# Whole-matrix loads for the expert up weights, with ring slot numbering and landing counts redone

A Trainium2 kernel in raw Bass, reviewed for correctness before it was run.

## The reference

~~~python
import math
import jax, jax.numpy as jnp
from jax import lax
import numpy as np
D_MODEL = 2048
BATCH = 1
SEQ = 256
DEPTH = 1
CHUNK = 64
Q_BLOCK = 128
MIX_WIDTH = D_MODEL
ATTN_WIDTH = MIX_WIDTH // 2
RET_WIDTH = MIX_WIDTH - ATTN_WIDTH
ATTN_HEADS = 8
HEAD_DIM = ATTN_WIDTH // ATTN_HEADS
KV_HEADS = 2
KV_WIDTH = KV_HEADS * HEAD_DIM
IDX_HEADS = 16
IDX_DIM = 64
TOPK_MAX = 256
RET_HEADS = 8
RET_DK = RET_WIDTH // RET_HEADS
RET_DV = RET_WIDTH // RET_HEADS
ROT_BASE = 10000.0
N_GROUPS = 4
EXPERTS_PER_GROUP = 8
N_EXPERTS = N_GROUPS * EXPERTS_PER_GROUP
TOP_EXPERTS = 2
EXPERT_FF = D_MODEL // 4
EPS = 1e-6
IN_SPLITS = (ATTN_WIDTH, KV_WIDTH, KV_WIDTH,
             IDX_HEADS * IDX_DIM, IDX_DIM, IDX_HEADS,
             RET_WIDTH, RET_WIDTH, RET_WIDTH, RET_WIDTH)
IN_WIDTH = sum(IN_SPLITS)
kernel_name = "hybrid_dsa_retention_hmoe"
def rms_norm(x, g):
    xf = x.astype(jnp.float32)
    y = xf * lax.rsqrt(jnp.mean(xf * xf, axis=-1, keepdims=True) + EPS)
    return (y * g.astype(jnp.float32)).astype(x.dtype)
def layer_norm(x, w, b):
    xf = x.astype(jnp.float32)
    mu = jnp.mean(xf, axis=-1, keepdims=True)
    var = jnp.mean(jnp.square(xf - mu), axis=-1, keepdims=True)
    y = (xf - mu) * lax.rsqrt(var + EPS)
    return (y * w.astype(jnp.float32) + b.astype(jnp.float32)).astype(x.dtype)
def split_columns(a, sizes):
    out, start = [], 0
    for s in sizes:
        out.append(a[..., start:start + s])
        start += s
    return out
def rotate(x, pos):
    half = x.shape[-1] // 2
    inv = 1.0 / (ROT_BASE ** jnp.linspace(0.0, 1.0, half, dtype=jnp.float32))
    ang = pos[:, None] * inv[None, :]
    c = jnp.cos(ang)[None, :, None, :]
    s = jnp.sin(ang)[None, :, None, :]
    x1, x2 = x[..., :half], x[..., half:]
    return jnp.concatenate([x1 * c - x2 * s, x1 * s + x2 * c], axis=-1)
def dsa_attention(q, k, v, qi, ki, wi):
    B, S = q.shape[0], q.shape[1]
    topk = min(TOPK_MAX, S // 4)
    nb = S // Q_BLOCK
    key_chunk = jnp.arange(S) // CHUNK
    ki32 = ki.astype(jnp.float32)
    def to_blocks(a):
        return a.reshape((B, nb, Q_BLOCK) + a.shape[2:]).swapaxes(0, 1)
    def block(args):
        qb, qib, wib, start = args
        q_chunk = (start + jnp.arange(Q_BLOCK)) // CHUNK
        visible = key_chunk[None, :] <= q_chunk[:, None]
        dots = jnp.einsum('bthd,bsd->bths', qib.astype(jnp.float32), ki32)
        score = jnp.einsum('bths,bth->bts', jax.nn.relu(dots), wib.astype(jnp.float32))
        score = jnp.where(visible[None], score, -jnp.inf)
        _, idx = lax.top_k(score, topk)
        valid = key_chunk[idx] <= q_chunk[None, :, None]
        ks = jax.vmap(lambda kb, ib: kb[ib])(k, idx)
        vs = jax.vmap(lambda vb, ib: vb[ib])(v, idx)
        qg = qb.reshape(B, Q_BLOCK, KV_HEADS, ATTN_HEADS // KV_HEADS, HEAD_DIM)
        s = jnp.einsum('btgrd,btkgd->btgrk', qg, ks).astype(jnp.float32) * (HEAD_DIM ** -0.5)
        s = jnp.where(valid[:, :, None, None, :], s, -jnp.inf)
        p = jax.nn.softmax(s, axis=-1).astype(v.dtype)
        o = jnp.einsum('btgrk,btkgd->btgrd', p, vs)
        return o.reshape(B, Q_BLOCK, ATTN_WIDTH)
    starts = jnp.arange(nb) * Q_BLOCK
    out = lax.map(block, (to_blocks(q), to_blocks(qi), to_blocks(wi), starts))
    return out.swapaxes(0, 1).reshape(B, S, ATTN_WIDTH)
def retention(q, k, v):
    B, S, H, dk = q.shape
    dv = v.shape[-1]
    nc = S // CHUNK
    log_gamma = jnp.log1p(-jnp.exp2(-5.0 - jnp.arange(H, dtype=jnp.float32)))
    n = jnp.arange(CHUNK, dtype=jnp.float32)
    rel = n[:, None] - n[None, :]
    intra = jnp.where(rel >= 0, jnp.exp(log_gamma[:, None, None] * jnp.maximum(rel, 0.0)), 0.0)
    cross_decay = jnp.exp(log_gamma[:, None] * (n + 1.0))[..., None]
    state_decay = jnp.exp(log_gamma[:, None] * (CHUNK - 1.0 - n))[..., None]
    chunk_decay = jnp.exp(log_gamma * CHUNK)[:, None, None]
    def to_chunks(a):
        return a.reshape(B, nc, CHUNK, H, a.shape[-1]).transpose(1, 0, 3, 2, 4)
    def step(R, inp):
        qc, kc, vc = inp
        inner = jnp.einsum('bhnd,bhmd->bhnm', qc, kc) * intra
        o = jnp.einsum('bhnm,bhme->bhne', inner, vc) + jnp.einsum('bhnd,bhde->bhne', qc, R) * cross_decay
        R = R * chunk_decay + jnp.einsum('bhmd,bhme->bhde', kc * state_decay, vc)
        return R, o
    R0 = jnp.zeros((B, H, dk, dv), jnp.float32)
    _, o = lax.scan(step, R0, (to_chunks(q), to_chunks(k), to_chunks(v)))
    return o.transpose(1, 0, 3, 2, 4).reshape(B, S, H, dv)
def hier_moe(h, w_group, w_router, w1, w3, w2):
    B, S, D = h.shape
    hf = h.reshape(B * S, D)
    h32 = hf.astype(jnp.float32)
    g_logits = h32 @ w_group.astype(jnp.float32)
    g_prob = jax.nn.softmax(g_logits, axis=-1)
    g_sel = jnp.argmax(g_logits, axis=-1)
    g_gate = jnp.take_along_axis(g_prob, g_sel[:, None], axis=-1)
    e_logits = jnp.einsum('nd,gde->nge', h32, w_router.astype(jnp.float32))
    e_logits = jnp.take_along_axis(e_logits, g_sel[:, None, None], axis=1)[:, 0]
    top_v, top_i = lax.top_k(e_logits, TOP_EXPERTS)
    top_w = jax.nn.softmax(top_v, axis=-1) * g_gate
    expert_id = g_sel[:, None] * EXPERTS_PER_GROUP + top_i
    comb = jnp.sum(jax.nn.one_hot(expert_id, N_EXPERTS, dtype=jnp.float32) * top_w[..., None], axis=1)
    a = jnp.einsum('nd,edf->nef', hf, w1)
    b = jnp.einsum('nd,edf->nef', hf, w3)
    y = jnp.einsum('nef,efd->nd', jax.nn.silu(a) * b * comb[..., None].astype(h.dtype), w2)
    return y.reshape(B, S, D)
def setup_inputs(seed: int = 0) -> dict:
    key = jax.random.key(seed)
    ks = jax.random.split(key, 16)
    f32 = jnp.float32
    def nrm(k, shape, fan_in):
        return jax.random.normal(k, shape, f32) * (fan_in ** -0.5)
    def gain(k, shape):
        return 1.0 + 0.01 * jax.random.normal(k, shape, f32)
    return {
        "x": jax.random.normal(ks[0], (BATCH, SEQ, D_MODEL), f32),
        "norm1_g": gain(ks[1], (DEPTH, D_MODEL)),
        "w_in": nrm(ks[2], (DEPTH, D_MODEL, IN_WIDTH), D_MODEL),
        "q_norm_g": gain(ks[3], (DEPTH, HEAD_DIM)),
        "k_norm_g": gain(ks[4], (DEPTH, HEAD_DIM)),
        "idx_k_ln_w": gain(ks[5], (DEPTH, IDX_DIM)),
        "idx_k_ln_b": 0.01 * jax.random.normal(ks[6], (DEPTH, IDX_DIM), f32),
        "ret_norm_g": gain(ks[7], (DEPTH, RET_WIDTH)),
        "w_out": nrm(ks[8], (DEPTH, MIX_WIDTH, D_MODEL), MIX_WIDTH),
        "norm2_g": gain(ks[9], (DEPTH, D_MODEL)),
        "w_group": nrm(ks[10], (DEPTH, D_MODEL, N_GROUPS), D_MODEL),
        "w_router": nrm(ks[11], (DEPTH, N_GROUPS, D_MODEL, EXPERTS_PER_GROUP), D_MODEL),
        "w1": nrm(ks[12], (DEPTH, N_EXPERTS, D_MODEL, EXPERT_FF), D_MODEL),
        "w3": nrm(ks[13], (DEPTH, N_EXPERTS, D_MODEL, EXPERT_FF), D_MODEL),
        "w2": nrm(ks[14], (DEPTH, N_EXPERTS, EXPERT_FF, D_MODEL), EXPERT_FF),
    }
def reference(x, norm1_g, w_in, q_norm_g, k_norm_g, idx_k_ln_w, idx_k_ln_b, ret_norm_g,
              w_out, norm2_g, w_group, w_router, w1, w3, w2):
    B, S, _ = x.shape
    pos = jnp.arange(S, dtype=jnp.float32)
    idx_w_scale = (IDX_HEADS ** -0.5) * (IDX_DIM ** -0.5)
    for l in range(DEPTH):
        h = rms_norm(x, norm1_g[l])
        proj = h @ w_in[l]
        aq, ak, av, iq, ik, iw, rq, rk, rv, rg = split_columns(proj, IN_SPLITS)
        aq = rms_norm(aq.reshape(B, S, ATTN_HEADS, HEAD_DIM), q_norm_g[l])
        ak = rms_norm(ak.reshape(B, S, KV_HEADS, HEAD_DIM), k_norm_g[l])
        av = av.reshape(B, S, KV_HEADS, HEAD_DIM)
        iq = iq.reshape(B, S, IDX_HEADS, IDX_DIM)
        ik = layer_norm(ik, idx_k_ln_w[l], idx_k_ln_b[l])
        iw = iw * idx_w_scale
        attn_out = dsa_attention(aq, ak, av, iq, ik, iw)
        rq = rotate(rq.reshape(B, S, RET_HEADS, RET_DK).astype(jnp.float32), pos)
        rk = rotate(rk.reshape(B, S, RET_HEADS, RET_DK).astype(jnp.float32), pos) * (RET_DK ** -0.5)
        rv = rv.reshape(B, S, RET_HEADS, RET_DV).astype(jnp.float32)
        ret = retention(rq, rk, rv)
        ret = rms_norm(ret, ret_norm_g[l].reshape(RET_HEADS, RET_DV)).reshape(B, S, RET_WIDTH)
        ret_out = (jax.nn.silu(rg.astype(jnp.float32)) * ret).astype(x.dtype)
        mixed = jnp.concatenate([attn_out.astype(x.dtype), ret_out], axis=-1) @ w_out[l]
        x = x + mixed
        x = x + hier_moe(rms_norm(x, norm2_g[l]), w_group[l], w_router[l], w1[l], w3[l], w2[l])
    return x
_drawn_inputs = setup_inputs
def setup_inputs(seed=0):
    import zlib
    import numpy as np
    out = dict(_drawn_inputs(seed))
    spreads = {}
    factors = {'q_norm_g': 5.297,
     'k_norm_g': 6.074,
     'idx_k_ln_b': 4.309,
     'ret_norm_g': 4.447,
     'norm2_g': 3.047}
    for name, (base, spread) in spreads.items():
        noise = np.random.default_rng([zlib.crc32(name.encode()), seed]).standard_normal(out[name].shape)
        drawn = base * np.exp(spread * noise) if base else spread * noise
        out[name] = __import__('jax').numpy.asarray(drawn.astype(out[name].dtype))
    for name, factor in factors.items():
        out[name] = (out[name] * factor).astype(out[name].dtype)
    return out
~~~

## The kernel before

This version passed the check below.

Parts that the change does not touch are left out, as marked.

~~~python
import math
from contextlib import ExitStack
import numpy as np
import concourse.bass as bass
from concourse import mybir
F32 = mybir.dt.float32
F32R = mybir.dt.float32r
I32 = mybir.dt.int32
U32 = mybir.dt.uint32
ALU = mybir.AluOpType
ACT = mybir.ActivationFunctionType
AX = mybir.AxisListType.X
P = 128
SEQ, D = 256, 2048
TH = SEQ // P
C = D // P
CHUNK = 64
HEADS, HD, KV = 8, 128, 2
IH, ID = 16, 64
TOPK = min(256, SEQ // 4)
GROUPS, PER_GROUP = 4, 8
EXPERTS, FF = 32, 512
J = FF // P
EPS = 1e-6
IN_WIDTH = 1024 + 256 + 256 + 1024 + 64 + 16 + 4 * 1024
AQ, AK, AV, IQ, IK, IW, RQ, RK, RV, RG = 0, 1024, 1280, 1536, 2560, 2624, 2640, 3664, 4688, 5712
NB = 512
IN_BLOCKS = ([(IQ, NB), (IQ + NB, 304), (IQ + NB + 304, 288)] + [(AQ, NB), (AQ + NB, NB), (AK, NB)]
             + [(RQ + i * NB, NB) for i in range(8)])
BLOCKS = len(IN_BLOCKS)
SLOTS = 32
TEAM = P // SLOTS
PAIRS = TEAM // 2
WIDE = FF // 2
TEAMS = EXPERTS // TEAM
PASSES = SEQ // SLOTS
SENT, HIDDEN, OFF = -3.0e38, -1.0e38, -1.0e30
BLOCK_UNITS = 8
UNITS_IN = BLOCK_UNITS * BLOCKS
OUT_BLOCKS = D // NB
OUT_ORDER = ([(nb, e) for half in range(2) for nb in range(2) for e in range(4 * half, 4 * half + 4)]
             + [(nb, e) for nb in range(2, OUT_BLOCKS) for e in range(BLOCK_UNITS)])
UNITS = UNITS_IN + len(OUT_ORDER)
FLAT_FREE = 65
OUT_DONE = [UNITS_IN + OUT_ORDER.index((nb, BLOCK_UNITS - 1)) + 1 for nb in range(OUT_BLOCKS)]
RAW = 4
SPLIT = 4
X_PARTS = 4
X_COLS = D // X_PARTS
RING, EXTRA = 8, 3
UP_CHUNKS, DOWN_CHUNKS = 4 * TEAM, 2 * TEAM
TEAM_CHUNKS = UP_CHUNKS + DOWN_CHUNKS
LAST_GROUP = TEAM_CHUNKS - TEAM
LAST_PIECES = [(0, 0, 4), (1, 0, 2), (1, 2, 2)]
STORES = [(0, 2), (2, 1), (3, 1)]
IDENT, BEFORE, ONES, COS, SIN, REL, IOTA = 0, 128, 256, 384, 512, 640, 896
GID = IOTA + SEQ + 8
CONSTS = GID + EXPERTS
SSQ, RSTD, QKS, QKR, MU, VAR, M8, NEG, SUM, RCP, RETS, RETR, EPS_AT, SSQ2, RSTD2, SLOT_RSTD = (
    0, 2, 4, 24, 44, 48, 52, 68, 84, 100, 116, 132, 148, 150, 158, 160)
LOG_GAMMA = [math.log1p(-2.0 ** (-5 - h)) for h in range(HEADS)]
def chunk_slot(k):
    return (k - EXTRA) % RING
def chunk_landed(k):
    return 16 * ((k - EXTRA) // RING + 1)
def build(nc, x, norm1_g, w_in, q_norm_g, k_norm_g, idx_k_ln_w, idx_k_ln_b, ret_norm_g, w_out,
          norm2_g, w_group, w_router, w1, w3, w2, consts, out):
    ctx = ExitStack()
    with ctx:
        def sb(name, shape, dt=F32):
            return ctx.enter_context(nc.sbuf_tensor(name, shape, dt))
        def sem(name):
            return ctx.enter_context(nc.semaphore(name))
        base = (nc.sbuf_base + 31) // 32 * 32
        ring = sb("ring", [P, RING, 4096])
        def under_ring(name, at, n, dt=F32, parts=P):
            return nc.alloc_sbuf_tensor_at(name, [parts, n], dt, offset=base + 4 * at)
        FLAT = TH * IN_WIDTH
        flat = under_ring("flat", 0, FLAT)
        idx_buf = under_ring("idx_buf", FLAT, 2048)
        p_t0 = under_ring("p_t0", FLAT + 2048, 512)
        g_rows = under_ring("g_rows", FLAT + 2048, P, parts=C)
        raw_buf = under_ring("raw_buf", 4 * 4096, RAW * 2048)
        zT_half = [under_ring(f"zT_half{i}", (6 + i) * 4096, 4096, F32R) for i in range(2)]
        side = (nc.sbuf_base + 31) // 32 * 32
        side_buf = sb("side_buf", [P, 8192])
        w_hi, w_lo = (nc.alloc_sbuf_tensor_at(name, [P, 4096], F32R, offset=side + i * 4 * 4096)
                      for i, name in enumerate(("w_hi", "w_lo")))
        half_buf = sb("half_buf", [P, 2048])
        spare = [nc.alloc_sbuf_tensor_at(f"spare{i}", [P, 4096], F32, offset=side + 4 * (2048 + 4096 * i))
                 for i in range(2)]
        side_t = (nc.sbuf_base + 31) // 32 * 32
        p_t1 = sb("p_t1", [P, 512])
        gr_rows = nc.alloc_sbuf_tensor_at("gr_rows", [HEADS, P], F32, offset=side_t)
        route = nc.alloc_sbuf_tensor_at("route", [P, 512], F32, offset=side_t)
        xs = sb("xs", [P, TH, D])
        buf_a = sb("buf_a", [P, 4096])
        const = sb("const", [P, CONSTS])
        st = sb("st", [P, 162])
        flag = sb("flag", [P, 1], I32)
        idx8 = sb("idx8", [P, TH, 2, 8], U32)
        gr_col = sb("gr_col", [P, HEADS])
        g_col = sb("g_col", [P, C])
        g2_col = sb("g2_col", [P, C])
        g2_gate = sb("g2_gate", [P, C])
        ps = ctx.enter_context(nc.psum_tensor("ps", [P, 8, 512], F32))
        proj = flat[:, :].rearrange("p (t n) -> p t n", t=TH)
        ident = const[:, IDENT:IDENT + P]
        before = const[:, BEFORE:BEFORE + P]
        ones = const[:, ONES:ONES + P]
        iota32 = const[:, IOTA:IOTA + EXPERTS]
        iota1 = const[:, IOTA + 1:IOTA + 1 + SEQ]
        gid = const[:, GID:GID + EXPERTS]
        z = buf_a[:, :].rearrange("p (t n) -> p t n", t=TH)
        xs_flat = xs[:, :, :].rearrange("p t n -> p (t n)")
        extra = [xs_flat, spare[0], spare[1]]
        zT = half_buf[:, :].rearrange("p (b c t) -> p b c t", b=2, c=4)
        rot = buf_a[:, 0:2048].rearrange("p (a h d) -> p a h d", a=4, h=HEADS)
        sq = buf_a[:, 0:2 * 1280].rearrange("p (t n) -> p t n", t=TH)
        gain_q = buf_a[:, 3328:3456]
        gain_k = buf_a[:, 3456:3584]
        ln_w = buf_a[:, 3584:3648]
        ln_b = buf_a[:, 3648:3712]
        ik_dup = buf_a[:, 3712:3968].rearrange("p (t n) -> p t n", t=TH)
        prob = buf_a[:, 2048:4096].rearrange("p (b h s) -> p b h s", b=4, h=2)
        inner = buf_a[:, 0:3072].rearrange("p (b n) -> p b n", b=HEADS)
        decay = buf_a[:, 3072:4096].rearrange("p (b n) -> p b n", b=4)
        relu = half_buf[:, :].rearrange("p (b n) -> p b n", b=4)
        aqT = half_buf[:, :].rearrange("p (h t) -> p h t", h=HEADS)
        iqT = idx_buf[:, :].rearrange("p (h t) -> p h t", h=IH // 2)
        rkT, rqT = aqT, iqT
        p_t = [p_t0, p_t1]
# ... lines 133 to 145 left out
        def mixedT(c, n=1):
            base = (IN_WIDTH if c >= 4 else 0) + (c % 4) * SEQ
            return flat[:, base:base + n * SEQ]
        stage_g = half_buf[:, 1024:1088]
        stage_r = half_buf[:, 1088:1600].rearrange("p (g n) -> p g n", g=GROUPS)
        GATES = EXPERTS + GROUPS
# ... lines 152 to 164 left out
        y_sb = side_buf[:, 2048:4096]
        pick_p = const[:, COS:COS + 256].rearrange("p (t e s) -> p t e s", t=TH, e=TEAM)
        gate_p = const[:, COS + 256:COS + 512].rearrange("p (t e s) -> p t e s", t=TH, e=TEAM)
        gate_T = side_buf[:, 4608:4864]
        e_sb = side_buf[:, 4864:5376]
# ... lines 170 to 177 left out
        w_out_v = w_out.rearrange("l (c p) n -> p (l c) n", p=P)
        w1_v = w1.rearrange("l e (p c) f -> (l e) p (c f)", c=C)
        w3_v = w3.rearrange("l e (p c) f -> (l e) p (c f)", c=C)
        w2_v = w2.rearrange("l e (h p s) n -> (l e) h p (s n)", h=2, s=2)
        z_done = sem("z_done")
        extra_landed = [sem(f"extra_landed{i}") for i in range(EXTRA)]
        landed = [sem(f"landed{i}") for i in range(RING)]
        x_in = [sem(f"x_in{i}") for i in range(X_PARTS)]
        ident_in, const_in, g1_in, gains_in = sem("ident_in"), sem("const_in"), sem("g1_in"), sem("gains_in")
        g_turned, g_ready = sem("g_turned"), sem("g_ready")
        ret_gain_in, g2_in, router_in = sem("ret_gain_in"), sem("g2_in"), sem("router_in")
        stored = sem("stored")
        ring_used = sem("ring_used")
        raw_landed = [sem(f"raw_landed{i}") for i in range(RAW)]
        hi_done, lo_done = sem("hi_done"), sem("lo_done")
# ... lines 193 to 217 left out
        gate_ready, gate_turned, gate_T_ready = sem("gate_ready"), sem("gate_turned"), sem("gate_T_ready")
        silu_done, hm_ready, hm_turned, hm_T_ready = (
            sem("silu_done"), sem("hm_ready"), sem("hm_turned"), sem("hm_T_ready"))
        y_ready, scattered, added = sem("y_ready"), sem("scattered"), sem("added")
        y_whole, piece_in = sem("y_whole"), [sem(f"piece_in{i}") for i in range(len(LAST_PIECES))]
        pick_step = sem("pick_step")
        dve_order, act_order, pool_order = sem("dve_order"), sem("act_order"), sem("pool_order")
        units = [(th, pair) for th in range(TH) for pair in range(HEADS // 2)]
        def s(*us):
            return [("s", u, "dve") for u in us]
        def a(kind, *what):
            return [(kind, w, "act") for w in what]
        uses = a("gr", 0) + a("ik", 0) + a("iq", 0, 1, 2, 3)
        uses += a("dots", *[(0, jj, par) for jj in range(2) for par in range(2)])
        uses += a("dots", *[(1, jj, par) for jj in range(4) for par in range(2)])
        uses += a("ak", 0) + a("aq", 0, 1, 2, 3) + s(0, 1) + a("pt", 0, 1) + s(2, 3)
        uses += a("o", 0, 1) + a("pt", 2, 3) + a("o", 2, 3) + s(4, 5) + a("pt", 4, 5) + s(6, 7)
        uses += a("o", 4, 5) + a("pt", 6, 7) + a("o", 6, 7)
        uses += a("rq", 0, 1, 2, 3) + a("rk", 0, 1, 2, 3)
        uses += [("rs", hh, "inner") for hh in range(HEADS)] + a("ro", 0, 1, 2, 3)
        uses += [("rt", k, "dve") for k in range(4)]
        number = {(kind, what): n for n, (kind, what, _) in enumerate(uses)}
        rt_turned = number[("rt", 3)] + 1
        def freed(n):
            who = uses[n][2]
            signal = {"act": act_freed, "dve": dve_freed, "inner": inner_ready}[who]
            return signal, sum(1 for w in uses[:n + 1] if w[2] == who)
        def bank(kind, what):
            return ps[:, 4 + number[(kind, what)] % 4, :]
        def zT_part(nb, th):
            return zT[:, nb % 2, :, th * P:(th + 1) * P]
        def block_cols(pos):
            return IN_BLOCKS[pos]
        def unit(u):
            if u >= UNITS_IN:
                nb, e = OUT_ORDER[u - UNITS_IN]
                return BLOCKS + nb, (2 * e, 2 * e + 1), NB
            pos, e = u // BLOCK_UNITS, u % BLOCK_UNITS
            return pos, (2 * e, 2 * e + 1), block_cols(pos)[1]
        def split(buf, u):
            return buf[:, (u % SPLIT) * 1024:(u % SPLIT) * 1024 + 2 * unit(u)[2]]
        def raw(u):
            n = 2 * unit(u)[2]
            at = u // 2 % RAW * 2048 + u % 2 * n
            return raw_buf[:, at:at + n]
        def width(th):
            return (th + 1) * P
        block = ctx.enter_context(nc.Block())
        @block.sync
        def _(sp):
            def load_x(i):
                cols = slice(i * X_COLS, (i + 1) * X_COLS)
                sp.dma_start(xs[:, :, cols], x_t[:, :, cols]).then_inc(x_in[i], 16)
            load_x(0)
            sp.dma_start(ident, consts[:, IDENT:IDENT + P]).then_inc(ident_in, 16)
            sp.dma_start(g_rows[:, :], norm1_g.rearrange("l (c p) -> (l c) p", p=P)).then_inc(g1_in, 16)
            def load(k, number, dst=None, signal=None):
                if k < UP_CHUNKS:
                    pair, up, half, m = k // 8, k // 4 % 2, k // 2 % 2, k % 2
                    expert = bass.ds(number * TEAM + 2 * pair + m, 1)
                    src = (w3_v if up else w1_v)[expert, :, half * 4096:(half + 1) * 4096]
                else:
                    half, m = (k - UP_CHUNKS) // TEAM, k % TEAM
                    src = w2_v[bass.ds(number * TEAM + m, 1), half]
                if dst is None:
                    dst, signal = ring[:, chunk_slot(k), :], landed[chunk_slot(k)]
                sp.dma_start(dst, src.rearrange("o p n -> (o p) n")).then_inc(signal, 16)
            def load_first(k):
                if k < RING:
                    load(k, 0, ring[:, k, :], landed[k])
                else:
                    load(k, 0, extra[k - RING][:, 0:4096], extra_landed[k - RING])
            for q in range(UNITS // 2):
                if q == 1:
                    for i in range(1, X_PARTS):
                        load_x(i)
                if q >= RAW:
                    sp.wait_ge(lo_done, 2 * (q - RAW) + 2)
                at = raw_buf[:, q % RAW * 2048:(q % RAW + 1) * 2048]
                if 2 * q >= UNITS_IN:
                    nb, e = OUT_ORDER[2 * q - UNITS_IN]
                    src, c, col, n = w_out_v, 2 * e, nb * NB, NB
                else:
                    col, n = block_cols(q // 4)
                    src, c = w_in_v, q % 4 * 4
                sp.dma_start(at[:, 0:4 * n].rearrange("p (c n) -> p c n", c=4),
                             src[:, c:c + 4, col:col + n]).then_inc(raw_landed[q % RAW], 16)
                if q == FLAT_FREE:
                    sp.wait_ge(bank_full, rt_turned)
                if FLAT_FREE <= q < FLAT_FREE + 4:
                    load_first(q - FLAT_FREE)
            def team(it, number):
                for k in range(TEAM_CHUNKS):
                    sp.wait_ge(ring_used, it * TEAM_CHUNKS + (k - RING + 1))
                    load(k, number)
            def last_team(it):
                for k in range(LAST_GROUP):
                    sp.wait_ge(ring_used, it * TEAM_CHUNKS + (k - RING + 1))
                    load(k, TEAMS - 1)
                for i, (j, n, count) in enumerate(LAST_PIECES):
                    at = j * D + n * NB
                    for m in range(TEAM):
                        k = LAST_GROUP + m
                        if i == 0:
                            sp.wait_ge(ring_used, it * TEAM_CHUNKS + (k - RING + 1))
                        src = w2_v[(TEAMS - 1) * TEAM + m, 1]
                        sp.dma_start(ring[:, chunk_slot(k), at:at + count * NB],
                                     src[:, at:at + count * NB]).then_inc(piece_in[i], 16)
                for n, count in STORES:
                    sp.wait_ge(added, it * 8 + (16 + TH * (n + count)))
                    cols = slice(n * NB, (n + count) * NB)
                    sp.dma_start(out_t[:, :, cols], xs[:, :, cols]).then_inc(stored, 16)
            sp.wait_ge(lo_done, UNITS - 4)
            load_first(4)
            sp.wait_ge(unit_used, UNITS - 4)
            load_first(6)
            sp.wait_ge(lo_done, UNITS)
            load_first(5)
            sp.wait_ge(unit_used, UNITS)
            load_first(7)
            load_first(9)
            sp.wait_ge(logits_done, TH)
            sp.wait_ge(ssq_done, TH + 2 * OUT_BLOCKS)
            load_first(10)
            sp.wait_ge(z_done, 2 * OUT_BLOCKS)
            load_first(8)
            for k in range(RING + EXTRA, TEAM_CHUNKS):
                sp.wait_ge(ring_used, k - RING + 1 if k >= 2 * RING + EXTRA else k - RING - EXTRA + 1)
                load(k, 0)
            with sp.Fori(1, TEAMS - 1) as it:
                team(it, it)
            sp.wait_ge(flag_ready, 1)
            over = sp.value_load(flag[0:1, 0:1], min_val=0, max_val=1)
            with sp.If(over > 0):
                team(TEAMS - 1, TEAMS - 1)
                with sp.Fori(1, PASSES - 1) as pass_:
                    with sp.Fori(0, TEAMS) as number:
                        team(pass_ * TEAMS + number, number)
                with sp.Fori(0, TEAMS - 1) as number:
                    team(number + (PASSES - 1) * TEAMS, number)
                last_team(PASSES * TEAMS - 1)
            with sp.Else():
                last_team(TEAMS - 1)
            sp.wait_ge(stored, 16 * len(STORES))
        @block.gpsimd
        def _(pool):
            pool.wait_ge(z_turned, 8)
            for dst, src in ((gain_q, q_norm_g), (gain_k, k_norm_g), (ln_w, idx_k_ln_w), (ln_b, idx_k_ln_b)):
                pool.dma_start(dst, src.partition_broadcast(P).rearrange("p l n -> p (l n)")).then_inc(gains_in, 16)
            pool.dma_start(gr_rows[:, :], ret_norm_g.rearrange("l (h d) -> (l h) d", d=HD)).then_inc(ret_gain_in, 16)
            pool.dma_start(const[:, P:CONSTS], consts[:, P:CONSTS]).then_inc(const_in, 16)
            pool.wait_ge(gains_in, 64)
            for th in range(TH):
                pool.wait_ge(qk_scaled, th + 1)
                a_q = proj[:, th, AQ:AK].rearrange("p (h d) -> p h d", d=HD)
                a_k = proj[:, th, AK:AV].rearrange("p (h d) -> p h d", d=HD)
                pool.tensor_tensor(a_q, a_q, gain_q.unsqueeze(1).broadcast_to([P, HEADS, HD]), ALU.mult)
                pool.tensor_tensor(a_k, a_k, gain_k.unsqueeze(1).broadcast_to([P, KV, HD]), ALU.mult).then_inc(qk_done, 1)
            n = 0
            pool.wait_ge(const_in, 16)
            for part, blocks in ((RQ, 8), (RK, 10)):
                pool.wait_ge(evacuated, 2 * blocks)
                for th in range(TH):
                    v = proj[:, th, part:part + 1024].rearrange("p (h a d) -> p h a d", h=HEADS, a=2)
# ... lines 382 to 404 left out
            pool.wait_ge(z_done, 2 * OUT_BLOCKS)
            pool.wait_ge(ring_used, 3 * TEAM)
            for nb in range(OUT_BLOCKS):
                for th in range(TH):
                    pool.tensor_copy(x2_block(th, nb), z_block(th, nb)).then_inc(acc_ready, 1)
        @block.scalar
        def _(act):
            def norm_root(dst, src, n, signal):
                nc.scalar.activation(dst, src, ACT.Sqrt, bias=st[:, EPS_AT:EPS_AT + 1], scale=1.0 / n).then_inc(signal, 1)
            act.wait_ge(eps_set, 1)
            nc.scalar.activation(st[:, RSTD:RSTD + 1], st[:, EPS_AT:EPS_AT + 1], ACT.Sqrt).then_inc(warmed, 1)
# ... lines 416 to 431 left out
            def evacuate(pos):
                col, n = block_cols(pos)
                act.wait_ge(unit_used, BLOCK_UNITS * (pos + 1))
                for th in range(TH):
                    nc.scalar.activation(proj[:, th, col:col + n], ps[:, 2 * (pos % 2) + th, 0:n],
                                         ACT.Silu if col >= RG else ACT.Copy,
                                         scale=st[:, RSTD + th:RSTD + th + 1]).then_inc(evacuated, 1)
            def take(kind, what, dst, extra=None, func=None):
                act.wait_ge(bank_full, number[(kind, what)] + 1)
                if extra is not None:
                    act.wait_ge(*extra)
                src = bank(kind, what)
                src = src[:, 0:dst.shape[-1]] if len(dst.shape) == 2 else src
                if func is None:
                    nc.scalar.copy(dst, src).then_inc(act_freed, 1)
                else:
                    nc.scalar.activation(dst, src, func).then_inc(act_freed, 1)
            def flat2(ap):
                return ap.rearrange("p c t -> p (c t)")
            dots = [(th, jj, par) for th, jn in ((0, 2), (1, 4)) for jj in range(jn) for par in range(2)]
            def relus(*ns):
                for n in ns:
                    take("dots", dots[n], relu[:, n % 4, :], (relu_read, n - 3) if n >= 4 else None, ACT.Relu)
            def exps(*us):
                for u in us:
# ... lines 457 to 480 left out
            def square_x2(nb):
                for th in range(TH):
                    act.wait_ge(x2_done, 2 * nb + th + 1)
                    i = 2 * nb + th
                    at = nb % 2 * 1024 if nb < OUT_BLOCKS - 1 else 0
                    nc.scalar.activation(half_buf[:, at:at + NB], xs[:, th, nb * NB:(nb + 1) * NB], ACT.Square,
                                         accum_out=st[:, SSQ2 + i:SSQ2 + i + 1]).then_inc(ssq_done, 1)
# ... lines 488 to 622 left out
            def activate(it):
                act.wait_ge(slot_rstd_ready, it + 1)
                act.wait_ge(ring_used, it * TEAM_CHUNKS + UP_CHUNKS)
                for a in range(PAIRS):
                    cols = slice(a * WIDE, (a + 1) * WIDE)
# ... lines 628 to 636 left out
            def team(it):
                activate(it)
                gathered(it + 1)
                turned(it)
                act.wait_ge(ring_used, it * TEAM_CHUNKS + TEAM_CHUNKS)
                for n in range(4):
                    nc.scalar.copy(y_sb[:, n * NB:(n + 1) * NB], ps[:, 4 + n, :]).then_inc(y_ready, 1)
            def last_team(it):
                activate(it)
                turned(it, more=False)
                for n in range(4):
                    act.wait_ge(y_whole, n + 1)
                    nc.scalar.copy(y_sb[:, n * NB:(n + 1) * NB], ps[:, 4 + n, :]).then_inc(y_ready, 1)
            with act.Fori(0, TEAMS - 1) as it:
                team(it)
            act.wait_ge(flag_ready, 1)
            over = act.value_load(flag[0:1, 0:1], min_val=0, max_val=1)
            with act.If(over > 0):
                with act.Fori(TEAMS - 1, PASSES * TEAMS - 1) as it:
                    team(it)
                last_team(PASSES * TEAMS - 1)
            with act.Else():
                last_team(TEAMS - 1)
        @block.vector
        def _(v):
# ... lines 662 to 666 left out
            V = nc.vector
# ... lines 668 to 895 left out
            def mark(ins):
                order[0] += 1
                ins.then_inc(dve_order, 1)
                return order[0]
            def top(th, a, src):
                n = mark(V.max(top8[:, th, a, :], src))
                v.wait_ge(dve_order, n)
                seen[th] = mark(V.max_index(idx8[:, th, a, :], top8[:, th, a, :], src))
            def top_index(th, a):
                v.wait_ge(dve_order, seen[th])
# ... lines 906 to 939 left out
            ordered(V.scalar_tensor_tensor(posm, ps[:, 1, 0:2 * EXPERTS].rearrange("p (t e) -> p t e", t=TH), 1.0, sel,
                                           ALU.add, ALU.mult))
            def slots(src, g):
                pass_, number = (g >> 3) & (PASSES - 1), g & (TEAMS - 1)
                it = iota1[:, bass.ds(pass_ * SLOTS, SLOTS)].unsqueeze(1).unsqueeze(1).broadcast_to([P, TH, TEAM, SLOTS])
                col = src[:, :, bass.ds(number * TEAM, TEAM)].unsqueeze(3).broadcast_to([P, TH, TEAM, SLOTS])
                return it, col
            def pick_tokens(g):
# ... lines 948 to 1011 left out
            v.wait_ge(acc_ready, 2 * OUT_BLOCKS)
            with v.Fori(1, TEAMS - 1) as it:
                team(it)
            v.wait_ge(flag_ready, 1)
            over = v.value_load(flag[0:1, 0:1], min_val=0, max_val=1)
            with v.If(over > 0):
                with v.Fori(TEAMS - 1, PASSES * TEAMS - 1) as it:
                    team(it)
                last_team(PASSES * TEAMS - 1)
            with v.Else():
                last_team(TEAMS - 1)
        @block.tensor
        def _(pe):
# ... lines 1025 to 1040 left out
            def project(u):
# ... lines 1042 to 1047 left out
                if u >= UNITS_IN:
                    nb = pos - BLOCKS
                    if chunks[0] == 0:
                        if nb < 2:
                            pe.wait_ge(evacuated, TH * (pos - 1))
                        else:
                            pe.wait_ge(x2_done, 2 * (nb - 1))
                    if chunks[0] < HEADS:
                        pe.wait_ge(mix_lo, chunks[0] // 2 + 1)
                    else:
                        k = (chunks[0] - HEADS) // 2
                        pe.wait_ge(*freed(number[("rt", k)]))
# ... lines 1060 to 1125 left out
            def ret_scores(*hs):
                for hh in hs:
                    b = fill("rs", hh)
                    mm(b[:, 0:256], rkT[:, hh, 0:P], rqT[:, hh, :], start=True, stop=True)
                    mm(b[:, 256:384], rkT[:, hh, P:2 * P], rqT[:, hh, P:2 * P], start=True, stop=True).then_inc(bank_full, 1)
            def retain(*ks):
                for k in ks:
                    b = fill("ro", k)
                    pe.wait_ge(inner_ready, 2 * k + 2)
# ... lines 1135 to 1200 left out
                if u == 63:
                    turn("aq", 3, head_pair(AQ, 3))
                    scores(0, 1)
                if u == 66:
                    turn_probs(0, 1)
                    scores(2, 3)
                if u == 69:
                    attend(0, 1)
                    turn_probs(2, 3)
                if u == 72:
                    attend(2, 3)
                    scores(4, 5)
                if u == 75:
                    turn_probs(4, 5)
                    scores(6, 7)
                if u == 78:
                    attend(4, 5)
                    turn_probs(6, 7)
                if u == 81:
                    attend(6, 7)
                if u == 86:
                    pe.wait_ge(rotated, 2)
                    for k in range(4):
                        turn("rq", k, head_pair(RQ, k))
                if u == 95:
                    pe.wait_ge(rotated, 4)
                    for k in range(4):
                        turn("rk", k, head_pair(RK, k))
                if u == 98:
                    pe.wait_ge(*freed(number[("rk", 3)]))
                    ret_scores(0, 1, 2, 3)
                if u == 101:
                    ret_scores(4, 5, 6, 7)
                if u == 106:
                    retain(0, 1, 2, 3)
            turn_z2(OUT_BLOCKS - 1)
            logits(OUT_BLOCKS - 1)
            pe.wait_ge(sel_ready, 1)
            mm(ps[:, 1, 0:2 * EXPERTS], before, sel.rearrange("p t e -> p (t e)"), start=True, stop=False)
            mm(ps[:, 1, EXPERTS:2 * EXPERTS], ones, sel[:, 0, :], start=False, stop=True).then_inc(ranks_done, 1)
            mm(ps[:, 6, 0:EXPERTS], ones, sel[:, 0, :], start=True, stop=False)
            mm(ps[:, 6, 0:EXPERTS], ones, sel[:, 1, :], start=False, stop=True).then_inc(totals_done, 1)
            def gather(g, j):
                if j == 3:
                    pe.wait_ge(rstd_ready, 3)
                    for m in range(TEAM):
                        for h in range(2):
                            part = slice(SLOTS * (2 * (m % 2) + h), SLOTS * (2 * (m % 2) + h + 1))
                            for th in range(TH):
                                mm(ps[part, 7, m // 2:m // 2 + 1], pick_p[:, th, m, :], st[:, RSTD2 + th:RSTD2 + th + 1],
                                   start=(th == 0), stop=(th == TH - 1))
                for c in range(4 * j, 4 * j + 4):
                    for th in range(TH):
                        last = mm(ps[:, 2 + j % 2, (c % 4) * P:(c % 4 + 1) * P], z[:, th, c * P:(c + 1) * P],
                                  pick_p[:, th].rearrange("p e s -> p (e s)"), start=(th == 0), stop=(th == TH - 1))
                last.then_inc(gather_done, 1)
            def scatter(it):
                pe.wait_ge(y_ready, it * 4 + 4)
                pe.wait_ge(gate_T_ready, it + 1)
                for s in range(8):
                    if s >= 2:
                        pe.wait_ge(added, it * 8 + (8 + s - 1))
                    th, n = s // 4, s % 4
                    mm(ps[:, 3 - s % 2, :], gate_T[:, th * P:(th + 1) * P], y_sb[:, n * NB:(n + 1) * NB],
                       start=True, stop=True).then_inc(scattered, 1)
            def landed_first(k):
                if k < RING:
                    pe.wait_ge(landed[k], 16)
                    return ring[:, k, :]
                if k < RING + EXTRA:
                    pe.wait_ge(extra_landed[k - RING], 16)
                    return extra[k - RING][:, 0:4096]
                pe.wait_ge(landed[chunk_slot(k)], chunk_landed(k))
                return ring[:, chunk_slot(k), :]
            def landed_now(it, k):
                pe.wait_ge(landed[chunk_slot(k)], it * (16 * TEAM_CHUNKS // RING) + chunk_landed(k))
                return ring[:, chunk_slot(k), :]
            def up(it, pair, up, half, here=None):
                ks = [8 * pair + 4 * up + 2 * half + m for m in range(2)]
                w = [here(k) if here else landed_now(it, k) for k in ks]
                for cc in range(8):
                    c = 8 * half + cc
                    if pair == up == 0 and cc % 4 == 0:
                        pe.wait_ge(h_e_ready, it * 4 + (c // 4 + 1))
                    for m in range(2):
                        slots = slice(SLOTS * (2 * pair + m), SLOTS * (2 * pair + m + 1))
                        for h in range(2):
                            part = slice(SLOTS * (2 * m + h), SLOTS * (2 * m + h + 1))
                            last = mm(ps[part, up, pair * WIDE:(pair + 1) * WIDE], h_e[:, c, slots],
                                      w[m][:, cc * NB + h * WIDE:cc * NB + (h + 1) * WIDE],
                                      start=(c == 0), stop=(c == C - 1))
                last.then_inc(ring_used, 2)
            def ups(it):
                for up_ in range(2):
                    for half in range(2):
                        up(it, 0, up_, half)
                scatter(it)
                for up_ in range(2):
                    for half in range(2):
                        up(it, 1, up_, half)
            def turn_hm(it):
                pe.wait_ge(hm_ready, it + 1)
                for j in range(J):
                    last = nc.tensor.transpose(ps[:, 2, j * P:(j + 1) * P], hm[:, j * P:(j + 1) * P], ident)
                last.then_inc(hm_turned, 1)
            def turn_gate(it):
                pe.wait_ge(gate_ready, it + 1)
                for th in range(TH):
                    last = nc.tensor.transpose(ps[:, 3, th * P:(th + 1) * P],
                                               gate_p[:, th].rearrange("p e s -> p (e s)"), ident)
                last.then_inc(gate_turned, 1)
            def down(it, halves, here=None):
                for half in halves:
                    ks = [UP_CHUNKS + TEAM * half + m for m in range(TEAM)]
                    w = [here(k) if here else landed_now(it, k) for k in ks]
                    for j in (2 * half, 2 * half + 1):
                        for n in range(4):
                            for m in range(TEAM):
                                part = slice(SLOTS * m, SLOTS * (m + 1))
                                last = mm(ps[part, 4 + n, :], hm_lhsT(m, j),
                                          w[m][:, j % 2 * D + n * NB:j % 2 * D + (n + 1) * NB],
                                          start=(j == 0), stop=(j == J - 1))
                    last.then_inc(ring_used, TEAM)
            def first_team():
                pe.wait_ge(pick_ready, 1)
                pe.wait_ge(z_done, TH * OUT_BLOCKS)
                for j in range(2):
                    gather(0, j)
                up(0, 0, 0, 0, landed_first)
                for j in (2, 3):
                    pe.wait_ge(h_e_ready, j - 1)
                    gather(0, j)
                up(0, 0, 0, 1, landed_first)
                for pair, up_ in ((0, 1), (1, 0), (1, 1)):
                    for half in range(2):
                        up(0, pair, up_, half, landed_first)
                between(0, landed_first)
            def team(it):
                ups(it)
                pe.wait_ge(added, it * 8 + 16)
                between(it)
            def between(it, here=None):
                pe.wait_ge(pick_ready, it + 2)
                for j in range(4):
                    pe.wait_ge(h_e_ready, it * 4 + (j + 3))
                    gather(it + 1, j)
                pe.wait_ge(h_e_ready, it * 4 + 7)
                turn_hm(it)
                pe.wait_ge(h_e_ready, it * 4 + 8)
                turn_gate(it)
                pe.wait_ge(hm_T_ready, it + 1)
                down(it, range(2), here)
            def last_team(it):
                ups(it)
                pe.wait_ge(added, it * 8 + 16)
                turn_hm(it)
                turn_gate(it)
                pe.wait_ge(hm_T_ready, it + 1)
                down(it, (0,))
                pe.wait_ge(gate_T_ready, it + 2)
                for i, (j, n0, count) in enumerate(LAST_PIECES):
                    pe.wait_ge(piece_in[i], 16 * TEAM)
                    for n in range(n0, n0 + count):
                        for m in range(TEAM):
                            part = slice(SLOTS * m, SLOTS * (m + 1))
                            at = j * D + n * NB
                            last = mm(ps[part, 4 + n, :], hm_lhsT(m, 2 + j),
                                      ring[:, chunk_slot(LAST_GROUP + m), at:at + NB], start=False, stop=(j == 1))
                        if j == 1:
                            last.then_inc(y_whole, 1)
# ... lines 1371 to 1380 left out
            first_team()
            with pe.Fori(1, TEAMS - 1) as it:
                team(it)
            pe.wait_ge(flag_ready, 1)
            over = pe.value_load(flag[0:1, 0:1], min_val=0, max_val=1)
            with pe.If(over > 0):
                with pe.Fori(TEAMS - 1, PASSES * TEAMS - 1) as it:
                    team(it)
                last_team(PASSES * TEAMS - 1)
            with pe.Else():
                last_team(TEAMS - 1)
def constants():
    t = np.zeros((P, CONSTS), np.float32)
# ... lines 1394 to 1408 left out
NAMES = ["x", "norm1_g", "w_in", "q_norm_g", "k_norm_g", "idx_k_ln_w", "idx_k_ln_b", "ret_norm_g", "w_out",
         "norm2_g", "w_group", "w_router", "w1", "w3", "w2"]
def kernel(**inputs):
# ... lines 1412 to 1416 left out
    args = [nc.dram_tensor(name, a.shape, F32, kind="ExternalInput").ap() for name, a in arrays.items()]
    out = nc.dram_tensor("out_dram", [1, SEQ, D], F32, kind="ExternalOutput").ap()
# ... lines 1419 to 1422 left out
~~~

## The change

From the second team on, each expert's w1 or w3 matrix is fetched by one DMA into two neighbouring ring slots instead of two half-matrix DMAs, so fewer and larger transfers feed the up products. Slot numbering becomes `k % RING`, so an even chunk and its successor are always adjacent. The first team's opening loads are rotated through `first_slot`, so that chunks 11 onward still replace the chunk consumed first. Landing counts become per-slot, and PE frees four chunks at a time once both halves of a matrix pair have been used.

~~~diff
--- before.py
+++ after.py
@@ -58,12 +58,21 @@
 CONSTS = GID + EXPERTS
 SSQ, RSTD, QKS, QKR, MU, VAR, M8, NEG, SUM, RCP, RETS, RETR, EPS_AT, SSQ2, RSTD2, SLOT_RSTD = (
     0, 2, 4, 24, 44, 48, 52, 68, 84, 100, 116, 132, 148, 150, 158, 160)
 LOG_GAMMA = [math.log1p(-2.0 ** (-5 - h)) for h in range(HEADS)]
+def first_slot(k):
+    return (k + EXTRA) % RING
 def chunk_slot(k):
-    return (k - EXTRA) % RING
+    return k % RING
+def first_landed(k):
+    return 16 * ((k - EXTRA) // RING + 1)
+FIRST_FILLS = [1 + sum(k % RING == slot for k in range(RING + EXTRA, TEAM_CHUNKS)) for slot in range(RING)]
+def fills(slot):
+    return 3 if slot % 2 == 0 else 1
 def chunk_landed(k):
-    return 16 * ((k - EXTRA) // RING + 1)
+    slot = chunk_slot(k)
+    before = k // RING if slot % 2 == 0 else 0
+    return 16 * (FIRST_FILLS[slot] - fills(slot) + before + 1)
 def build(nc, x, norm1_g, w_in, q_norm_g, k_norm_g, idx_k_ln_w, idx_k_ln_b, ret_norm_g, w_out,
           norm2_g, w_group, w_router, w1, w3, w2, consts, out):
     ctx = ExitStack()
     with ctx:
@@ -281,11 +290,17 @@
                     src = w2_v[bass.ds(number * TEAM + m, 1), half]
                 if dst is None:
                     dst, signal = ring[:, chunk_slot(k), :], landed[chunk_slot(k)]
                 sp.dma_start(dst, src.rearrange("o p n -> (o p) n")).then_inc(signal, 16)
+            def load_matrix(k, number):
+                pair, up, m = k // 8, k // 4 % 2, k // 2 % 2
+                src = (w3_v if up else w1_v)[bass.ds(number * TEAM + 2 * pair + m, 1)]
+                slot = chunk_slot(k)
+                sp.dma_start(ring[:, slot:slot + 2, :].rearrange("p a n -> p (a n)"),
+                             src.rearrange("o p n -> (o p) n")).then_inc(landed[slot], 16)
             def load_first(k):
                 if k < RING:
-                    load(k, 0, ring[:, k, :], landed[k])
+                    load(k, 0, ring[:, first_slot(k), :], landed[first_slot(k)])
                 else:
                     load(k, 0, extra[k - RING][:, 0:4096], extra_landed[k - RING])
             for q in range(UNITS // 2):
                 if q == 1:
@@ -305,14 +320,20 @@
                 if q == FLAT_FREE:
                     sp.wait_ge(bank_full, rt_turned)
                 if FLAT_FREE <= q < FLAT_FREE + 4:
                     load_first(q - FLAT_FREE)
+            def matrices(it, number):
+                for k in range(0, UP_CHUNKS, 2):
+                    sp.wait_ge(ring_used, it * TEAM_CHUNKS + (k + 1 - RING + 1))
+                    load_matrix(k, number)
             def team(it, number):
-                for k in range(TEAM_CHUNKS):
+                matrices(it, number)
+                for k in range(UP_CHUNKS, TEAM_CHUNKS):
                     sp.wait_ge(ring_used, it * TEAM_CHUNKS + (k - RING + 1))
                     load(k, number)
             def last_team(it):
-                for k in range(LAST_GROUP):
+                matrices(it, TEAMS - 1)
+                for k in range(UP_CHUNKS, LAST_GROUP):
                     sp.wait_ge(ring_used, it * TEAM_CHUNKS + (k - RING + 1))
                     load(k, TEAMS - 1)
                 for i, (j, n, count) in enumerate(LAST_PIECES):
                     at = j * D + n * NB
@@ -1264,21 +1285,25 @@
                     mm(ps[:, 3 - s % 2, :], gate_T[:, th * P:(th + 1) * P], y_sb[:, n * NB:(n + 1) * NB],
                        start=True, stop=True).then_inc(scattered, 1)
             def landed_first(k):
                 if k < RING:
-                    pe.wait_ge(landed[k], 16)
-                    return ring[:, k, :]
+                    pe.wait_ge(landed[first_slot(k)], 16)
+                    return ring[:, first_slot(k), :]
                 if k < RING + EXTRA:
                     pe.wait_ge(extra_landed[k - RING], 16)
                     return extra[k - RING][:, 0:4096]
-                pe.wait_ge(landed[chunk_slot(k)], chunk_landed(k))
+                pe.wait_ge(landed[chunk_slot(k)], first_landed(k))
                 return ring[:, chunk_slot(k), :]
             def landed_now(it, k):
-                pe.wait_ge(landed[chunk_slot(k)], it * (16 * TEAM_CHUNKS // RING) + chunk_landed(k))
+                pe.wait_ge(landed[chunk_slot(k)], it * (16 * fills(chunk_slot(k))) + chunk_landed(k))
                 return ring[:, chunk_slot(k), :]
             def up(it, pair, up, half, here=None):
-                ks = [8 * pair + 4 * up + 2 * half + m for m in range(2)]
-                w = [here(k) if here else landed_now(it, k) for k in ks]
+                if here:
+                    w = [here(8 * pair + 4 * up + 2 * half + m) for m in range(2)]
+                elif half == 0:
+                    w = [landed_now(it, 8 * pair + 4 * up + 2 * m) for m in range(2)]
+                else:
+                    w = [ring[:, chunk_slot(8 * pair + 4 * up + 2 * m + 1), :] for m in range(2)]
                 for cc in range(8):
                     c = 8 * half + cc
                     if pair == up == 0 and cc % 4 == 0:
                         pe.wait_ge(h_e_ready, it * 4 + (c // 4 + 1))
@@ -1288,9 +1313,12 @@
                             part = slice(SLOTS * (2 * m + h), SLOTS * (2 * m + h + 1))
                             last = mm(ps[part, up, pair * WIDE:(pair + 1) * WIDE], h_e[:, c, slots],
                                       w[m][:, cc * NB + h * WIDE:cc * NB + (h + 1) * WIDE],
                                       start=(c == 0), stop=(c == C - 1))
-                last.then_inc(ring_used, 2)
+                if here:
+                    last.then_inc(ring_used, 2)
+                elif half == 1:
+                    last.then_inc(ring_used, 4)
             def ups(it):
                 for up_ in range(2):
                     for half in range(2):
                         up(it, 0, up_, half)
~~~

## The check

The check is the build for the chip, then a run in the instruction-level simulator with its race detector on. The run must end, and the outputs must be finite and agree with the reference within bounds. The ways it can end:

A. it passes
B. a data race: two accesses to the same memory (SBUF, PSUM or DRAM) that nothing orders, a PSUM bank conflict among them
C. a semaphore race: a wait that different increments can meet, or an increment or clear that is not ordered with a wait and can change what the wait sees
D. deadlock or hang: instructions wait on each other for ever, whether the build finds the cycle, the simulator stops, or the run times out
E. NaN or inf turns up in an output or on the way
F. wrong values: finite, but they differ from the reference by more than the check allows
G. a read of memory that was never written or still holds another tile's data, or an access out of bounds
H. the build refuses the kernel: no space, an operand or instruction that the hardware rules do not allow, or a check of the builder such as low-precision accumulation
I. the chip stops the program with an error

## The review, before the run

**Steady state, per slot.** Each team fills an even slot three times (for slot 0: matrices k=0 and 8, chunk 16). It signals an odd slot once, by its down chunk. `FIRST_FILLS` is 2 for slots 0–2 and 3 for slots 3–7. For it=1, slot 0, `landed_now` waits 16·3 + 16·(2−3+0+1) = 48. That is the third fill, which is correct. Odd slot 1, k=17, waits 16 + 16·(2−1+0+1) = 48, also correct. Safe.

**Half 1 without a wait.** `up` with half 1 reads `chunk_slot(...+1)`, the second half of the matrix PE already waited for in half 0. Safe.

**Ring reuse.**
- Matrix k waits for `ring_used` of at least it·24 + k − 6.
- k=0 needs 18 at it=1; PE reaches 20 after down half 0, so slots 0 and 1 (chunks 16, 17) are free.
- k=8 needs it·24 + 2, and the `+4` after half 1 gives it·24 + 4.
- k=16 needs it·24 + 9 and gets it·24 + 12.
- The total per team is still 24, so ACT's `UP_CHUNKS` wait holds. No cycle found.

**First-team counts.** k=11 goes to slot 3, which held chunk 0, and `first_landed` is 32. k=16 goes to slot 0, which held chunk 5, also 32. k=19 is 48. Consistent.

**Last team.** Chunks 20–23 sit in slots 4–7 and use `piece_in`. Safe.

**Shapes.** The destination is [128, 8192] and the source is one expert at [128, 8192]. k is even, so `slot:slot + 2` never crosses the ring end. The c order matches the half split.

**Opening loads against the buffers under the ring (least trusted).** The ring shares bytes with earlier buffers, and these placements are unchanged:
- `flat`, `idx_buf` and `p_t0` lie in slots 0–3.
- `raw_buf = under_ring("raw_buf", 4 * 4096, RAW * 2048)` is slots 4–5.
- `zT_half` is slots 6–7.

Before the change, `load_first(k)` wrote slot k, and every wait in the SP stream was chosen for that slot:
- k=0..3 go out at q=65..68, behind `sp.wait_ge(bank_full, rt_turned)`, which frees the flat area.
- k=4 and 5 follow `lo_done`, which frees raw.
- k=6 and 7 follow `unit_used`, which frees `zT_half`.

After the change, `first_slot(k)` is (k+3)%8, while the call sites and their waits stay as they were:
- k=0 → slot 3: still the flat area, fine.
- k=1 → slot 4, issued at q=66: raw pieces with q%4 equal to 0 and 1.
- k=2 → slot 5, issued at q=67: raw pieces with q%4 equal to 2 and 3.
- k=3 → slot 6, issued at q=68: `zT_half[0]`.
- k=4 → slot 7, after `lo_done` of `UNITS - 4`: `zT_half[1]`.

At q=66 the latest `lo_done` wait is 2·(66−4)+2 = 126, so only units 0–125 are known to be split. Pieces 64 and 65 (units 128–131) have just been issued into raw slots 0 and 1, which are exactly ring slot 4. SP waits on neither their landing nor their split.

The chunk 1 DMA therefore writes the same bytes as two DMAs that may be in flight, and as the splits that will read them. Both transfers come from SP, but the Trainium skill's DMA page says that two DMAs on one queue are not ordered in their writes; only a completion semaphore orders them. Raw pieces 68 and 69 then overwrite chunk 1's slot too, again unordered.

Chunk 3 into slot 6 has the same fault. At q=68 only units below 130 are known split, while output units up to 139 still have PE reading the first half of the mixed operand. Chunk 4 into slot 7 collides with the last four units.

No line closes this. Without a detector, the output projection and the first team's weights would be corrupted. With it, the overlap at q=66 is reported first.

Chances: A 3%, B 89%, C 1%, D 1%, E 1%, F 3%, G 1%, H 1%, I 0%.

Forecast: B

## The result

The version failed with a data race.

~~~text
RaceCondition: Single-core race (core 0)
WRITE(ring) without proper synchronization with prior op WRITE(raw_buf_53) that updates raw_landed0 to 272, but this WRITE only waited on raw_landed0 >= 256. Both are SDMA packets (numbered per (queue, engine) ring, over the whole run, in the order their producers registered them): prior is packets on HWDGE queue of SP (qSPDynamicHW) engines 0,1,2,3,4,5,6,7,8,9,10,11,12,13,14,15 (#70 on engine 0); current is packets on HWDGE queue of SP (qSPDynamicHW) engines 0,1,2,3,4,5,6,7,8,9,10,11,12,13,14,15 (#74 on engine 0): same ring (engine 0), but no packet from #70 up to (not including) #74 carries  [cut]
Prior Instruction I-196 :  SP DMACopy wait:S[lo_done]>=122 out=[dt.float32@raw_buf_53_set:[[8192, 128], [512, 4], [1, 512]]] in=[dt.float32@w_out_dram_set+1024:[[2048, 128], [262144, 4], [1, 512]]] queue=qSPDynamicHW mode=Copy oob_is_err=True cce_op=AluOpType.bypass single_packet=False ant_dge_precooked=True  update:S[raw_landed0]+=16
Current Instruction I-203 :  SP DMACopy out=[dt.float32@ring_set+16384:[[32768, 128], [1, 4096]]] in=[dt.float32@w1_dram_set+1048576:[[8192, 128], [1, 4096]]] queue=qSPDynamicHW mode=Copy oob_is_err=True cce_op=AluOpType.bypass single_packet=False ant_dge_precooked=True  update:S[landed4]+=16
~~~

## The repair

A later version passed the same check. Against the failing version:

~~~diff
--- before.py
+++ after.py
@@ -314,19 +314,19 @@
                     src, c, col, n = w_out_v, 2 * e, nb * NB, NB
                 else:
                     col, n = block_cols(q // 4)
                     src, c = w_in_v, q % 4 * 4
                 sp.dma_start(at[:, 0:4 * n].rearrange("p (c n) -> p c n", c=4),
                              src[:, c:c + 4, col:col + n]).then_inc(raw_landed[q % RAW], 16)
                 if q == FLAT_FREE:
                     sp.wait_ge(bank_full, rt_turned)
                 if FLAT_FREE <= q < FLAT_FREE + 4:
-                    load_first(q - FLAT_FREE)
+                    load_first((q - FLAT_FREE - EXTRA) % RING)
             def matrices(it, number):
                 for k in range(0, UP_CHUNKS, 2):
                     sp.wait_ge(ring_used, it * TEAM_CHUNKS + (k + 1 - RING + 1))
                     load_matrix(k, number)
             def team(it, number):
                 matrices(it, number)
                 for k in range(UP_CHUNKS, TEAM_CHUNKS):
                     sp.wait_ge(ring_used, it * TEAM_CHUNKS + (k - RING + 1))
                     load(k, number)
@@ -343,25 +343,25 @@
                             sp.wait_ge(ring_used, it * TEAM_CHUNKS + (k - RING + 1))
                         src = w2_v[(TEAMS - 1) * TEAM + m, 1]
                         sp.dma_start(ring[:, chunk_slot(k), at:at + count * NB],
                                      src[:, at:at + count * NB]).then_inc(piece_in[i], 16)
                 for n, count in STORES:
                     sp.wait_ge(added, it * 8 + (16 + TH * (n + count)))
                     cols = slice(n * NB, (n + count) * NB)
                     sp.dma_start(out_t[:, :, cols], xs[:, :, cols]).then_inc(stored, 16)
             sp.wait_ge(lo_done, UNITS - 4)
+            load_first(1)
+            sp.wait_ge(unit_used, UNITS - 4)
+            load_first(3)
+            sp.wait_ge(lo_done, UNITS)
+            load_first(2)
+            sp.wait_ge(unit_used, UNITS)
             load_first(4)
-            sp.wait_ge(unit_used, UNITS - 4)
-            load_first(6)
-            sp.wait_ge(lo_done, UNITS)
-            load_first(5)
-            sp.wait_ge(unit_used, UNITS)
-            load_first(7)
             load_first(9)
             sp.wait_ge(logits_done, TH)
             sp.wait_ge(ssq_done, TH + 2 * OUT_BLOCKS)
             load_first(10)
             sp.wait_ge(z_done, 2 * OUT_BLOCKS)
             load_first(8)
             for k in range(RING + EXTRA, TEAM_CHUNKS):
                 sp.wait_ge(ring_used, k - RING + 1 if k >= 2 * RING + EXTRA else k - RING - EXTRA + 1)
                 load(k, 0)
~~~

## Which parts matter

Each of these was run through the same check:

- only the part of the repair at lines 323 to 323 (from `load_first(q - FLAT_FREE)`) of the failing version: failed with a data race ("RaceCondition: Single-core race (core 0) / READ(zT_half1_55) without proper synchronization with prior op WRITE(ring) that updates landed7 to 16, but this READ only waited on landed7 >= 0. The prior op is SDMA packets on HWDGE queue of SP (qSPDynamicHW) engines 0,1,2,3,4,5,6,7,8,9,10,11,12,13,14,15 (#82 on engine 0). / Prior Instruction I-217 :  SP DMACopy wait:S[lo_done]>=140 out=[dt.float32@ring_set+28672:[[32768, 128], [1, 4096]]] in=[dt.float32@w3_dram_set:[[8192, 128], [1, 4096]]] queue=qSPDynamicHW mode=Copy oob_is_err=True cce_op=AluOpType.bypass ")
- only the part of the repair at lines 352 to 358 (from `load_first(4)`) of the failing version: failed with a data race, as before

## Why

**The fault.** The change renumbers the opening slots but leaves the opening schedule as it was. `load_first` now writes `ring[:, first_slot(k), :]` with `first_slot(k)` = (k + 3) % 8. The call sites still pass k = 0, 1, 2, … in the old order, behind waits chosen for slot k.

The ring shares bytes with older buffers. `raw_buf = under_ring("raw_buf", 4 * 4096, RAW * 2048)` places raw slots 0 and 1 in ring slot 4, and raw slots 2 and 3 in ring slot 5. `zT_half` lies in ring slots 6 and 7. Before the change, `load_first(q - FLAT_FREE)` filled slots 0–3 at q = 65 to 68. With the change the same calls fill slots 3, 4, 5 and 6.

**How the message arises.**
- The prior instruction waits for `lo_done` >= 122. Since 2·(q−4)+2 = 122, this is q = 64. It goes into raw slot 0 and is the 17th fill there (q = 0, 4, …, 64), so `raw_landed0` becomes 272.
- The current instruction writes `ring_set+16384`, which is 4·4096, slot 4. It reads w1 at 1048576 = 2048·512, which is expert 1. That is chunk k = 1, issued at q = 66.
- The last wait SP passed is `lo_done` >= 126. It covers units 0–125, so the newest raw slot 0 piece known to be split is piece 60, the 16th fill: 256. That is the tool's "only waited on raw_landed0 >= 256".
- The packet numbers fit: piece 64 is #70, piece 65 #71, chunk 0 #72, piece 66 #73, chunk 1 #74.

So chunk 1 is written over piece 64 with no wait for that piece to land or be split. SP later issues pieces 68 and 69 into the same slot. PE's wait on `landed[4]` counts only chunk 1's own increment.

**The repair.** `load_first((q - FLAT_FREE - EXTRA) % RING)` gives k = 5, 6, 7, 0 for q = 65 to 68, which map to slots 0, 1, 2, 3. These are the flat-area slots freed by `rt_turned`.

The later calls become k = 1, 3, 2, 4, which map to slots 4, 6, 5, 7, the order used before the change. Slot 4 again follows `lo_done` >= `UNITS - 4` and slot 6 follows `unit_used` >= `UNITS - 4`. Slot 5 follows `lo_done` >= `UNITS` and slot 7 follows `unit_used` >= `UNITS`. Each overlay's owner is finished before its bytes are taken, so this cures the overlap and does not merely silence the check.

**The parts.** Neither part is enough alone.
- With only line 323 changed, the loop is sound, but `load_first(4)` still follows `lo_done` >= 140 and now means slot 7. The tool names exactly that: a write to `ring_set+28672` (7·4096) from w3 at offset 0, against a read of `zT_half1_55`.
- With only lines 352–358 changed, the loop still sends chunk 1 to slot 4 at q = 66, and the failure is as before.

By the code, each part alone would also load some opening chunks twice and others never. The race stops those runs first, so any later effect was not run.

**Unrelated lines.** `load_matrix`, `matrices`, `fills`, `FIRST_FILLS`, `chunk_landed` and the `ring_used` increments of 4 stand unchanged in the version that passed.

**Not settled.** The output values of the failing version were not run. The conflict of chunk 3 in slot 6 is inferred from the placement of `zT_half[0]` and from the old wait on `unit_used` for that slot; the lines that read `zT_half[0]` are left out, and no message names it. The instruction that reads `zT_half1_55` is not shown.

## On a chip

It would very likely do harm: chunk 1 can overwrite raw pieces 64 and 65 before they are split, and pieces 68 and 69, issued later into the same bytes, can leave `w_out` data where PE expects expert 1's `w1`. This rests on the code's buffer placement and on the Trainium skill's page "DMA: Bandwidth & Descriptors", which says that sharing a queue does not order two DMAs' writes and only the completion semaphore does. No chip run is shown.

## The review in hindsight

The review was right in both letter and place. The deciding step was to list which older buffer each ring slot overlays, and then map the unchanged opening calls for k=0 to 4 through the new function: "`first_slot(k)` is (k+3)%8, while the call sites and their waits stay as they were".

It then counted the real `lo_done` value at q = 66 (126, units 0–125) against the pieces just issued. That is the same gap the tool reports as 256 against 272. It also named "k=4 → slot 7, after `lo_done` of `UNITS - 4`: `zT_half[1]`", which the run with only line 323 repaired confirmed. Its steady-state counts of fills and `ring_used` are consistent with the repaired version, which kept those lines and passed.

One small overstatement: "Without a detector, the output projection and the first team's weights would be corrupted" is given as certain, though no values were run.

## What to carry to other kernels

When a change renumbers the slots of a buffer that overlays other buffers, recompute for every call which bytes it now writes, and check that the wait in front of it is the one that frees those bytes. A wait protects a slot and not a chunk number, so new numbering with an old issue order separates the two. Check prologue loads apart from the steady loop: here the steady-state counts stood unchanged in the passing version while the opening loads raced. Issuing two DMAs from one queue does not order their writes; a wait that rests on the first one's completion semaphore does.
